# A change to a kernel

A Trainium2 kernel in raw Bass. Each change is traced through the code before it is run; then its result is given, and at the end why.

## The inputs

From the reference program:

~~~python
D_MODEL = 1024
BATCH = 1
SEQ = 256
DEPTH = 4
N_MIXERS = 3
SB_HEADS = 16
SB_HEAD_DIM = D_MODEL // SB_HEADS
SB_BLOCK = 128
SSD_EXPAND = 2
SSD_D_INNER = SSD_EXPAND * D_MODEL
SSD_HEAD_DIM = 64
SSD_HEADS = SSD_D_INNER // SSD_HEAD_DIM
SSD_GROUPS = 8
SSD_HPG = SSD_HEADS // SSD_GROUPS
SSD_STATE = 128
SSD_CONV = 4
SSD_CHUNK = 128
SSD_CONV_DIM = SSD_D_INNER + 2 * SSD_GROUPS * SSD_STATE
SSD_IN_DIM = SSD_D_INNER + SSD_CONV_DIM + SSD_HEADS
SSD_NORM_GROUP = SSD_D_INNER // SSD_GROUPS
SC_WIDTH = 3
D_FF = 2816
RMS_EPS = 1e-6
N_SB_LAYERS = (DEPTH + 2) // 3
N_SSD_LAYERS = (DEPTH + 1) // 3
N_SC_LAYERS = DEPTH // 3
kernel_name = "hybrid_sb_ssd_shortconv_macaron"
_drawn_inputs = setup_inputs
def setup_inputs(seed: int = 0) -> dict:
    key = jax.random.key(seed)
    ks = jax.random.split(key, 24)
    f32 = jnp.float32
    def wn(k, shape, fan_in):
        return jax.random.normal(k, shape, f32) * (fan_in ** -0.5)
    def gain(k, shape):
        return 1.0 + 0.01 * jax.random.normal(k, shape, f32)
    dt0 = jnp.exp(jax.random.uniform(ks[14], (N_SSD_LAYERS, SSD_HEADS), f32)
                  * (np.log(0.1) - np.log(0.001)) + np.log(0.001))
    dt_bias = dt0 + jnp.log(-jnp.expm1(-dt0))
    return {
        "x": jax.random.normal(ks[0], (BATCH, SEQ, D_MODEL), f32),
        "ffn1_norm": gain(ks[1], (DEPTH, D_MODEL)),
        "ffn1_w_gu": wn(ks[2], (DEPTH, D_MODEL, 2 * D_FF), D_MODEL),
        "ffn1_w_down": wn(ks[3], (DEPTH, D_FF, D_MODEL), D_FF),
        "mix_norm": gain(ks[4], (DEPTH, D_MODEL)),
        "ffn2_norm": gain(ks[5], (DEPTH, D_MODEL)),
        "ffn2_w_gu": wn(ks[6], (DEPTH, D_MODEL, 2 * D_FF), D_MODEL),
        "ffn2_w_down": wn(ks[7], (DEPTH, D_FF, D_MODEL), D_FF),
        "sb_w_qkv": wn(ks[8], (N_SB_LAYERS, D_MODEL, 3 * D_MODEL), D_MODEL),
        "sb_w_o": wn(ks[9], (N_SB_LAYERS, D_MODEL, D_MODEL), D_MODEL),
        "ssd_w_in": wn(ks[10], (N_SSD_LAYERS, D_MODEL, SSD_IN_DIM), D_MODEL),
        "ssd_conv_w": wn(ks[11], (N_SSD_LAYERS, SSD_CONV, SSD_CONV_DIM), SSD_CONV),
        "ssd_conv_b": 0.01 * jax.random.normal(ks[12], (N_SSD_LAYERS, SSD_CONV_DIM), f32),
        "ssd_dt_bias": dt_bias,
        "ssd_a_log": jnp.log(jax.random.uniform(ks[15], (N_SSD_LAYERS, SSD_HEADS), f32, 1.0, 16.0)),
        "ssd_d": gain(ks[16], (N_SSD_LAYERS, SSD_HEADS)),
        "ssd_norm": gain(ks[17], (N_SSD_LAYERS, SSD_D_INNER)),
        "ssd_w_out": wn(ks[18], (N_SSD_LAYERS, SSD_D_INNER, D_MODEL), SSD_D_INNER),
        "sc_w_in": wn(ks[19], (N_SC_LAYERS, D_MODEL, 3 * D_MODEL), D_MODEL),
        "sc_conv_w": wn(ks[20], (N_SC_LAYERS, SC_WIDTH, D_MODEL), SC_WIDTH),
        "sc_w_out": wn(ks[21], (N_SC_LAYERS, D_MODEL, D_MODEL), D_MODEL),
        "final_norm": gain(ks[22], (D_MODEL,)),
    }
def setup_inputs(seed=0):
    import zlib
    import numpy as np
    out = dict(_drawn_inputs(seed))
    spreads = {}
    factors = {'ffn1_norm': 5.483,
     'mix_norm': 2.973,
     'ffn2_norm': 7.427,
     'ssd_conv_b': 26.811,
     'ssd_d': 64.0,
     'ssd_norm': 56.256,
     'final_norm': 31.819}
    for name, (base, spread) in spreads.items():
        noise = np.random.default_rng([zlib.crc32(name.encode()), seed]).standard_normal(out[name].shape)
        drawn = base * np.exp(spread * noise) if base else spread * noise
        out[name] = __import__('jax').numpy.asarray(drawn.astype(out[name].dtype))
    for name, factor in factors.items():
        out[name] = (out[name] * factor).astype(out[name].dtype)
    return out
~~~

## The kernel

This version passes the check below. Parts that the changes do not touch are left out, as marked.

~~~python
from contextlib import ExitStack
import concourse.bass as bass
from concourse import mybir
F32 = mybir.dt.float32
F32R = mybir.dt.float32r
ACT = mybir.ActivationFunctionType
ALU = mybir.AluOpType
P = 128
SEQ, D, DFF = 256, 1024, 2816
HALVES = SEQ // P
KD = D // P
NB = D // 512
QUARTERS = NB * HALVES
EPS = 1e-6
HEADS, HEAD_DIM = 16, 64
HEADS_PER_J = 4
SSD_IN, SSD_INNER, SSD_G, SSD_HPG, SSD_P, SSD_N = 6176, 2048, 8, 4, 64, 128
# ... lines 18 to 20 left out
ARENA = 16000
LOG_EXP_SET = 6
BLOCK = 2048
# ... lines 24 to 63 left out
PHASES = [("ffn", 0, 0), ("attention", 0, 0), ("ffn", 0, 1),
# ... lines 65 to 68 left out
def build_trunk(nc, x, ffn1_norm, ffn1_w_gu, ffn1_w_down, mix_norm, ffn2_norm, ffn2_w_gu,
# ... lines 70 to 72 left out
    base, total = [], 0
# ... lines 74 to 78 left out
    def nth(kind, p):
        return sum(1 for k, _, _ in PHASES[:p] if k == kind)
    def before(p, **per_phase):
        return sum(per_phase.get(k, 0) for k, _, _ in PHASES[:p])
    def rows_before(p):
        return before(p, attention=1, ssd=1, conv=1)
    def raw_base(p):
        return before(p, ssd=3 * SSD_G, conv=2 * KD)
    def chan_base(p):
        return before(p, ssd=4 * SSD_G, conv=KD)
    def tap_base(p):
        return before(p, ssd=3 * 4 * SSD_G, conv=SC_W * KD)
    def tap_count(p, g, c, i):
        return tap_base(p) + 12 * g + 6 * (c // 2) + 2 * (i - 1) + c % 2 + 1
# ... lines 93 to 101 stand in the diff
        bounds = (0, 0, 2, 5, 9, 12, 16)
        return list(range(bounds[i], bounds[i + 1]))
    def out_blocks(kind):
        return {"attention": (12, 2), "ssd": (25, 4), "conv": (16, 2)}[kind]
    def rows(w, r0, nr, c0, nc_):
        return w[r0:r0 + nr * P, c0:c0 + nc_].rearrange("(k p) c -> p k c", p=P)
    def mixer_block(kind, index, i):
        if kind == "attention":
# ... lines 110 to 119 left out
        if kind == "ssd":
# ... lines 121 to 132 left out
            kq, n = divmod(i - 25, NB)
# ... lines 134 to 139 left out
        kh, n = divmod(i - 16, NB)
# ... lines 141 to 186 left out
    with ctx:
        ctx.enter_context(nc.allow_non_contiguous_dma(reason="parameter rows"))
        def sb(name, shape, dt=F32):
            return ctx.enter_context(nc.sbuf_tensor(name, shape, dt))
        def sem(name):
            return ctx.enter_context(nc.semaphore(name))
# ... lines 193 to 196 left out
        xt_hi = sb("xt_hi", [P, KD, SEQ], F32R)
        xt_lo = sb("xt_lo", [P, KD, SEQ], F32R)
        mt_hi = sb("mt_hi", [P, 2 * KD, SEQ], F32R)
        mt_lo = sb("mt_lo", [P, 2 * KD, SEQ], F32R)
# ... lines 201 to 215 left out
        rstd_row = sb("rstd_row", [P, SEQ])
        neg_half = sb("neg_half", [P, 2])
        arena = sb("arena", [P, ARENA])
        FFN_SLOTS = STAGE_SLOTS - SSD_STAGE_SLOTS
        TOP = ARENA - FFN_SLOTS * BLOCK
        stage += [arena[:, TOP + BLOCK * i:TOP + BLOCK * (i + 1)] for i in range(FFN_SLOTS)]
        used = [0]
        def area(n, fresh=False):
            if fresh:
                used[0] = 0
            v = arena[:, used[0]:used[0] + n]
            used[0] += n
            assert used[0] <= ARENA, used[0]
            return v
        xg = area(QUARTERS * 512, True).rearrange("p (i c) -> p i c", i=QUARTERS)
        xn = area(HALVES * D).rearrange("p (h c) -> p h c", h=HALVES)
        squares = area(QUARTERS * 512).rearrange("p (i c) -> p i c", i=QUARTERS)
        sg, hid = squares[:, 0:2, :], squares[:, 2:4, :]
        p1 = area(512)
        p5 = area(512)
        p57 = area(512)
        p16 = area(512)
        assert used[0] + 3 * P + D <= TOP
# ... lines 239 to 253 stand in the diff
            "p (c g r l) -> p c g r l", g=SSD_G, c=2, r=SSD_HPG)
        z_sb = area(HALVES * SSD_INNER).rearrange("p (h c) -> p h c", h=HALVES)
        chan = area(4 * SEQ).rearrange("p (c t) -> p c t", c=4)
        xdt = area(2 * 256).rearrange("p (h c) -> p h c", h=2)
        xd = area(2 * 256).rearrange("p (h c) -> p h c", h=2)
        x_end = area(256)
        h_prev = x_end
        b_tok = area(P)
        cb = area(2 * P).rearrange("p (c l) -> p c l", c=2)
        y_sb = area(2 * 256).rearrange("p (h c) -> p h c", h=2)
# ... lines 264 to 285 left out
        yss = sb("yss", [P, 2])
        yms = sb("yms", [P, 4])
        yrstd = sb("yrstd", [P, 2])
        bank = [ctx.enter_context(nc.psum_tensor(f"bank{i}", [P, 512], F32)) for i in range(8)]
        up = bank[4:6]
        tb = bank[6:8]
        z_bank = bank[4:7]
        def acc(i):
            return bank[i]
        stage_in = [sem(f"stage_in{i}") for i in range(STAGE_SLOTS)]
        hi_done = sem("hi_done")
        lo_done = sem("lo_done")
        block_used = sem("block_used")
        x_in = [sem(f"x_in{n}") for n in range(NB)]
# ... lines 300 to 313 left out
        diag_done = sem("diag_done")
        xs_scaled = sem("xs_scaled")
        xs2_hi_done = sem("xs2_hi_done")
        xs2_lo_done = sem("xs2_lo_done")
# ... lines 318 to 323 left out
        xt_lo_done = sem("xt_lo_done")
# ... lines 325 to 338 left out
        mt_ps = sem("mt_ps")
        mt_src = sem("mt_src")
        mt_hi_done = sem("mt_hi_done")
        mt_lo_done = sem("mt_lo_done")
# ... lines 343 to 346 left out
        xd_done = sem("xd_done")
        z_silu = sem("z_silu")
        v_ps, v_done = sem("v_ps"), sem("v_done")
        qk_ps, qk_done = sem("qk_ps"), sem("qk_done")
# ... lines 351 to 356 stand in the diff
        acum_t_done, seg_out = sem("acum_t_done"), sem("seg_out")
        seg_in = [sem(f"seg_in{q}") for q in range(4)]
        zz_ps, zz_done = sem("zz_ps"), sem("zz_done")
        raw_ps, tap_first, tap_done, chan_done = sem("raw_ps"), sem("tap_first"), sem("tap_done"), sem("chan_done")
# ... lines 361 to 371 left out
        def acc_wait(eng, p, i):
            kind = PHASES[p][0]
            if i == 3:
                eng.wait_ge(block_used, base[p + 1])
            elif kind == "ffn":
                eng.wait_ge(acc_ready, before(p, ffn=3, attention=2, ssd=2, conv=2) + i + 1)
            elif i == 1:
                eng.wait_ge(block_used, base[p + 1] - 1)
            else:
                eng.wait_ge(acc_ready, before(p, ffn=3, attention=2, ssd=2, conv=2) + i // 2 + 1)
# ... lines 382 to 398 left out
        CBIAS = YNORM + SSD_INNER // P
        SCTAPS = CBIAS + SSD_CONV_DIM // P
        @block.sync
        def _(sp):
# ... lines 403 to 414 left out
            def load(m):
# ... lines 416 to 421 left out
                dst, done = stage[slot], stage_in[slot]
# ... lines 423 to 460 left out
        def _(pool):
            pool.memset(ident[:, :], 0.0).then_inc(const_zero, 1)
            pool.wait_ge(const_zero, 1)
            pool.affine_select(out=ident[:, :], in_=ident[:, :], compare_op=ALU.not_equal, fill=1.0,
                               base=0, pattern=[[-1, P]], channel_multiplier=1).then_inc(const_done, 1)
# ... lines 466 to 473 left out
            pool.affine_select(out=upper[:, :], in_=upper[:, :], compare_op=ALU.is_ge, fill=0.0,
                               base=0, pattern=[[1, P]], channel_multiplier=-1).then_inc(const_done, 1)
            pool.affine_select(out=neg_lower[:, :], in_=neg_lower[:, :], compare_op=ALU.is_ge, fill=0.0,
                               base=0, pattern=[[-1, P]], channel_multiplier=1).then_inc(const_done, 1)
            pool.affine_select(out=keep[:, :], in_=keep[:, :], compare_op=ALU.is_gt, fill=0.0,
                               base=0, pattern=[[1, P]], channel_multiplier=-1).then_inc(const_done, 1)
            pool.affine_select(out=bar[:, :], in_=bar[:, :], compare_op=ALU.is_gt, fill=-1e30,
                               base=0, pattern=[[1, P]], channel_multiplier=-1).then_inc(const_done, 1)
# ... lines 482 to 484 left out
            def root(mean, t, result, step_sem, first, done, scale):
                pool.tensor_scalar(t[:, 2:4], mean, scale, EPS, ALU.mult, ALU.add).then_inc(step_sem, 1)
                pool.wait_ge(step_sem, first)
                pool.tensor_tensor(result, t[:, 2:4], neg_half[:, :], ALU.pow).then_inc(done, 1)
            def phase_rstd(p):
                pool.wait_ge(sq_done, QUARTERS * (p + 1))
                pool.tensor_tensor(ms[:, 0:2], ss[:, 0:2], ss[:, 2:4], ALU.add).then_inc(rms_step, 1)
                pool.wait_ge(rms_step, 2 * p + 1)
                root(ms[:, 0:2], ms, rstd[:, :], rms_step, 2 * p + 2, rstd_done, 1.0 / D)
# ... lines 494 to 496 left out
                if PHASES[p][0] == "ffn":
                    pool.tensor_scalar(half_rstd[:, :], rstd[:, :], 0.5, None, ALU.mult).then_inc(half_done, 1)
                    return
                if rows_before(p) >= 1:
                    pool.wait_ge(row_ps, rows_before(p))
# ... lines 502 to 507 stand in the diff
                for u in range(N_UNITS):
                    if UNITS[u] != "S":
                        continue
                    b22 = rows(w_gu, 512, 4, unit_col(u), 512)
                    other, to = home[p, u, "B12"][0], home[p, u, "B11"][0]
                    pool.wait_ge(w_summed, 2 * sums_before(nth("ffn", p), u) + SUM_STEP["A1"])
                    pool.dma_start(stage[other][:, :].rearrange("p (k c) -> p k c", k=4), b22,
                                   accum_op=ALU.add).then_inc(a3_in, 16)
                    pool.wait_ge(lo_done, base[p] + FFN_ORDER.index((u, "A1")) + 1)
                    pool.dma_start(stage[to][:, :].rearrange("p (k c) -> p k c", k=4), b22,
                                   accum_op=ALU.add).then_inc(a2_in, 16)
            for p in range(n_phases + 1):
                phase_rstd(p)
                if p < n_phases and PHASES[p][0] == "ffn":
                    weight_sums(p)
                if p < n_phases and PHASES[p][0] == "ssd":
                    def y_root(g):
                        pool.wait_ge(y_act, 2 * (g + 1))
                        root(yss[:, :], yms, yrstd[:, :], y_pool, g + 1, y_rstd, 1.0 / (SSD_INNER // SSD_G))
                    pool.wait_ge(xs2_lo_done, QUARTERS)
                    pool.wait_ge(acum_t_done, 1)
# ... lines 529 to 534 stand in the diff
                    for g in range(SSD_G):
                        if g >= 1:
                            y_root(g - 1)
                        pool.wait_ge(tok_dve, 2 * g + 1)
                        pool.wait_ge(decay_done, SSD_G + g + 1)
                        for c in range(2):
                            d = decay[:, c, g, :, :]
                            pool.tensor_tensor(d, d, cb[:, c:c + 1, :].to_broadcast([P, SSD_HPG, P]),
                                               ALU.mult).then_inc(wdec_done, 1)
                    y_root(SSD_G - 1)
        @block.scalar
        def _(act):
            def split(n):
                if n >= total:
                    return
                s, q, c = slot_of[n], n % SPLIT_SLOTS, block_columns(n)
                p = max(r for r in range(n_phases) if base[r] <= n)
                u, name = FFN_ORDER[n - base[p]] if PHASES[p][0] == "ffn" else (0, None)
                sums = sums_before(nth("ffn", p), u)
                if name in SUM_STEP:
                    act.wait_ge(w_summed, len(SUM_STEP) * sums + SUM_STEP[name])
                elif name == "A2":
                    act.wait_ge(a2_in, 16 * (sums + 1))
                elif name == "A3":
                    act.wait_ge(a3_in, 16 * (sums + 1))
                else:
                    act.wait_ge(stage_in[s], loaded[n])
                if n >= SPLIT_SLOTS:
                    act.wait_ge(block_used, n - SPLIT_SLOTS + 1)
                act.activation(w_hi[q][:, 0:c], stage[s][:, 0:c], ACT.Copy).then_inc(hi_done, 1)
# ... lines 565 to 600 left out
            def ffn(p):
                f, b0 = nth("ffn", p), base[p]
                def silu(u, i, cols, source):
                    if u == 0:
                        act.wait_ge(rstd_done, p + 1)
                    for h in range(HALVES):
# ... lines 607 to 609 left out
                        act.activation(sg[:, h, 0:cols], source(h), ACT.Silu,
                                       scale=rstd[:, h:h + 1]).then_inc(silu_done, 1)
# ... lines 612 to 648 left out
                for i in range(len(FFN_ORDER)):
                    if i == 2 and p == 0:
                        act.wait_ge(par_ps, 2)
                        act.activation(par[:, N_NORM:], tb[0][:, 0:N_TAP + N_REST], ACT.Copy).then_inc(par_sb, 1)
# ... lines 653 to 659 left out
            def attention(p):
# ... lines 661 to 665 left out
                act.add_instruction(mybir.InstLoadActFuncSet(
                    act_func_set_id=LOG_EXP_SET, name=nc.get_next_instruction_name(),
                    engine=mybir.EngineType.Activation))
                for n in range(NB):
                    for h in range(HALVES):
                        if h == 0:
# ... lines 672 to 701 stand in the diff
                        act.activation(sp_hi[:, h % 3, :], softplus[:, h % 2, :], ACT.Copy).then_inc(sp_hi_done, 1)
# ... lines 703 to 725 stand in the diff
                    act.activation(acum[:, :], tb[1][:, 0:CH], ACT.Copy).then_inc(dt_act, 1)
                    act.wait_ge(dt_act, 5)
                    act.activation(e_off[:, :], acum[:, SSD_HEADS:CH], ACT.Exp).then_inc(dt_act, 1)
                    act.wait_ge(dt_dve, 10)
                    act.activation(to_end[:, :], dts[:, 7, 0:SSD_HEADS], ACT.Exp).then_inc(dt_act, 1)
                def z_copy(n, halves=(0, 1)):
                    for h in halves:
                        if h == 0:
                            act.wait_ge(zz_ps, n + 1)
                        else:
                            act.wait_ge(block_used, b0 + 2 * n + 3)
                        act.activation(z_sb[:, h, 512 * n:512 * (n + 1)], up[h][:, :], ACT.Copy,
                                       scale=rstd[:, h:h + 1]).then_inc(zz_done, 1)
                def decay_exp(s):
                    act.wait_ge(seg_done, SSD_HPG * (s + 1))
                    d = decay[:, s // SSD_G, s % SSD_G, :, :]
                    act.activation(d, d, ACT.Exp).then_inc(decay_done, 1)
                z_copy(0, (0,))
                act.wait_ge(dt_dve, 1)
                act.activation(dts[:, 1, :], dts[:, 0, :], ACT.Abs).then_inc(dt_act, 1)
                act.wait_ge(dt_act, 1)
                act.activation(dts[:, 2, :], dts[:, 1, :], ACT.Exp, scale=-1.0).then_inc(dt_act, 1)
                act.wait_ge(dt_act, 2)
                act.activation(dts[:, 3, :], dts[:, 2, :], ACT.Ln, bias=1.0).then_inc(dt_act, 1)
                act.wait_ge(bc_in, 48)
                act.activation(dts[:, 8, 0:SSD_HEADS], a_log_bc[:, :], ACT.Exp).then_inc(dt_act, 1)
# ... lines 752 to 761 left out
                def conv_first(g, c):
# ... lines 763 to 770 left out
                    act.activation(chan[:, c, :], bank[c][:, 0:SEQ], ACT.Identity,
                                   bias=par[:, CBIAS + k:CBIAS + k + 1], scale=par[:, t:t + 1]).then_inc(tap_first, 1)
# ... lines 773 to 790 left out
                def y_hi(g):
                    act.wait_ge(mt_ps, mtp_base(p) + g + 1)
                    for c in range(2):
                        k = YNORM + 2 * g + c
                        last = act.activation(mt_hi[:, 2 * g + c, :], up[0][:, c * SEQ:(c + 1) * SEQ], ACT.Copy,
                                              scale=par[:, k:k + 1])
# ... lines 797 to 854 left out
        def _(dve):
            def split(n):
                if n >= total:
                    return
                s, q, c = slot_of[n], n % SPLIT_SLOTS, block_columns(n)
                dve.wait_ge(hi_done, n + 1)
                dve.tensor_tensor(w_lo[q][:, 0:c], stage[s][:, 0:c], w_hi[q][:, 0:c].bitcast(F32),
                                  ALU.subtract).then_inc(lo_done, 1)
# ... lines 863 to 916 left out
            def ffn(p):
# ... lines 918 to 968 left out
                def released(u, name, i):
# ... lines 970 to 976 left out
                    elif name == "B21":
                        dve.wait_ge(block_used, b0 + i + 1)
# ... lines 979 to 983 left out
                    elif name == "A4":
                        dve.wait_ge(block_used, b0 + i + 1)
# ... lines 986 to 995 left out
                for i in range(len(FFN_ORDER)):
# ... lines 997 to 1002 left out
                    if i + 2 < len(FFN_ORDER):
# ... lines 1004 to 1006 left out
                        elif name == "A3" and not BY_DMA:
                            weight_sum(u, "A2")
                        elif name == "B21":
                            weight_sum(u, "A4")
                    if i == 2 and N_SUMS:
                        x_sums_lo()
            def attention(p):
                a, b0 = nth("attention", p), base[p]
                for i in range(2, 8):
                    split(b0 + i)
                def qk_scale(j, c):
                    if c < 3:
# ... lines 1019 to 1039 stand in the diff
                for j in range(4):
                    split(b0 + 8 + 2 * j)
# ... lines 1042 to 1049 stand in the diff
                        if h >= 2:
# ... lines 1051 to 1057 stand in the diff
                                          ALU.mult).then_inc(sp_masked, 1)
                        dve.wait_ge(sp_hi_done, H + 1)
                        dve.tensor_tensor(sp_lo[:, h % 3, :], softplus[:, h % 2, :], sp_hi[:, h % 3, :].bitcast(F32),
                                          ALU.subtract).then_inc(sp_done, 1)
                        if m == 2 and j < 3:
# ... lines 1063 to 1071 stand in the diff
            def ssd(p):
                b0 = base[p]
                split(b0 + 2)
                row = lambda k: dts[:, k, :]
                both = lambda v: v.unsqueeze(1).to_broadcast([P, 2, SSD_HEADS])
                pair = lambda v: v.rearrange("p (c h) -> p c h", c=2)
                dve.wait_ge(row_done, rows_before(p) + 1)
                for i in range(QUARTERS):
                    h = i % 2
# ... lines 1081 to 1095 stand in the diff
                for h in range(HALVES):
                    cols = slice(SSD_HEADS * h, SSD_HEADS * (h + 1))
                    mm = dve.scalar_tensor_tensor(row(0)[:, cols], bank[1][:, cols], rstd[:, h:h + 1], dt_bias_bc[:, :],
                                                  ALU.mult, ALU.add)
                mm.then_inc(dt_dve, 1)
                dve.wait_ge(dt_act, 3)
                chain(dt_dve, 2, dve.tensor_scalar(row(4), row(2), 1.0, None, ALU.add))
                chain(dt_dve, 3, dve.tensor_scalar(row(5), row(4), 1.0, None, ALU.subtract))
                chain(dt_dve, 4, dve.tensor_tensor(row(1), row(2), row(5), ALU.subtract))
# ... lines 1105 to 1109 left out
                dve.scalar_tensor_tensor(pair(row(0)), pair(row(6)), -1.0, both(dts[:, 8, 0:SSD_HEADS]),
                                         ALU.mult, ALU.mult).then_inc(dt_dve, 1)
# ... lines 1112 to 1114 left out
                dve.tensor_tensor(dta_lo[:, :], row(0), dta_hi[:, :].bitcast(F32), ALU.subtract).then_inc(dta_split, 1)
                def segments(s):
                    c, g = divmod(s, SSD_G)
                    dve.wait_ge(seg_in[2 * c + g // 4], 16)
                    for r in range(SSD_HPG):
                        col = SSD_HEADS * c + SSD_HPG * g + r
                        dve.tensor_scalar(decay[:, c, g, r, :], decay[:, c, g, r, :],
                                          acum[:, col:col + 1], 0.0, ALU.subtract, ALU.min).then_inc(seg_done, 1)
                split(b0 + 4)
# ... lines 1124 to 1129 stand in the diff
                        segments(s)
                    split(b0 + 6 + i)
                def taps(g, c0):
                    for i in range(1, SSD_CONV):
                        for c in (c0, c0 + 1):
# ... lines 1135 to 1139 left out
                            dve.scalar_tensor_tensor(chan[:, c, i:SEQ], bank[c][:, 0:SEQ - i], par[:, t:t + 1],
                                                     chan[:, c, i:SEQ], ALU.mult, ALU.add).then_inc(tap_done, 1)
                def heads(v):
                    return v.rearrange("p (r d) -> p r d", r=SSD_HPG)
                def y_rows(g):
# ... lines 1145 to 1147 left out
                    dve.tensor_tensor(y_sb[:, 0, :], up[0][:, 0:256], xd[:, 0, :], ALU.add).then_inc(y_step, 1)
                    dve.tensor_tensor(heads(y_sb[:, 1, :]), heads(up[1][:, 256:512]),
                                      by_column(e_off[:, h0:h0 + SSD_HPG], SSD_P), ALU.mult).then_inc(y_step, 1)
# ... lines 1151 to 1153 left out
                    dve.tensor_tensor(y_sb[:, :, :], y_sb[:, :, :], z_sb[:, :, 256 * g:256 * (g + 1)],
                                      ALU.mult).then_inc(y_step, 1)
                def y_lo(g):
                    dve.wait_ge(mt_hi_done, mt_base(p) + g + 1)
# ... lines 1158 to 1162 left out
                    last.then_inc(mt_lo_done, 1)
# ... lines 1164 to 1245 left out
        def _(pe):
            PASSES = ((0, 0), (0, 1), (1, 0))
# ... lines 1248 to 1253 left out
            def w_stationary(out_, x_, w, passes, start, stop):
                for a, b in passes:
                    mm = pe.matmul(out_, w[b], x_[a], start=start and (a, b) == (0, 0), stop=stop and (a, b) == (1, 0),
                                   skip_group_check=True)
# ... lines 1258 to 1296 left out
            def ffn(p):
# ... lines 1298 to 1315 left out
                def first_block(n, kh):
                    for passes in parts_of(True):
                        for h in range(HALVES):
# ... lines 1319 to 1322 left out
                            for k in range(4):
                                mm = x_stationary(bank[4 + h][:, :], x_pair(4 * kh + k, h * P, P), w_pair(n, 512 * k, 512),
                                                  passes, start=kh == 0 and k == 0, stop=kh == 1 and k == 3)
# ... lines 1326 to 1412 left out
            def out_part(p, kq, nb, h, ks=range(4)):
                kind = PHASES[p][0]
                first, nk = out_blocks(kind)
                n, i = base[p] + first + NB * kq + nb, 2 * nb + h
# ... lines 1417 to 1423 stand in the diff
                    t = (slice(None), 4 * kq + k, slice(h * P, (h + 1) * P))
                    mm = x_stationary(acc(i)[:, :], (mt_hi[t], mt_lo[t]), w_pair(n, 512 * k, 512), PASSES,
                                      start=kq == 0 and k == 0, stop=kq == nk - 1 and k == 3)
                if ks[-1] < 3:
                    return
                if h == 1:
                    mm.then_inc(block_used, 1)
                elif kq == nk - 1:
                    mm.then_inc(acc_ready, 1)
                if kq == nk - 1:
                    entry_early(p + 1, i)
            def out_projection(p, from_kq=0):
                for kq in range(from_kq, out_blocks(PHASES[p][0])[1]):
                    for nb in range(NB):
                        for h in range(HALVES):
                            out_part(p, kq, nb, h)
            def by_channel(n, kh, c, width, out_, signal, passes=PASSES):
                for k in range(4):
                    mm = w_stationary(out_, x_pair(4 * kh + k), w_pair(n, width * k + P * c, P), passes,
                                      start=kh == 0 and k == 0, stop=kh == 1 and k == 3)
                if signal is not None:
                    mm.then_inc(signal, 1)
            def attention(p):
                a, b0 = nth("attention", p), base[p]
                for nb in range(NB):
                    for kh in range(2):
                        n = b0 + 2 * nb + kh
                        block_in(n)
                        if nb == 0:
                            pe.wait_ge(xt_hi_done, QUARTERS * p + 2 * kh + 2)
                        else:
                            pe.wait_ge(row_done, rows_before(p) + 1)
                        for passes in parts_of(nb == 0):
                            if passes == PASSES[2:]:
                                pe.wait_ge(xt_lo_done, QUARTERS * p + 2 * kh + 2)
                            for h in range(HALVES):
# ... lines 1460 to 1465 left out
                                if nb == 0 and kh == 0 and h == 0 and PASSES[0] in passes:
                                    entry_last(p)
                        mm.then_inc(block_used, 1)
                        if nb == 0 and kh == 0:
                            rstd_to_row(p)
                def qk_slice(j, s):
                    kh, c = divmod(s, 4)
                    n = b0 + 4 + 2 * j + kh
                    if c == 0:
                        block_in(n)
                    if kh == 0 and j >= 1:
                        pe.wait_ge(qk_done, 4 * (4 * a + j - 1) + c + 1)
                    by_channel(n, kh, c, 512, bank[c][:, 0:SEQ],
                               block_used if c == 3 else (qk_ps if kh == 1 else None))
                def scores(h):
                    j, m = divmod(h, HEADS_PER_J)
                    H = HEADS * a + h
                    pe.wait_ge(qk_done, 4 * (4 * a + j + 1))
                    if h >= 3:
                        pe.wait_ge(log_att_done, H - 2)
                    elif h == 0:
# ... lines 1487 to 1494 stand in the diff
                              skip_group_check=True).then_inc(z_ps, 1)
                def cumulate(h):
                    H = HEADS * a + h
# ... lines 1498 to 1500 left out
                    z = z_bank[h % 3]
                    for part in (sp_hi, sp_lo):
                        pe.matmul(z[:, 0:SEQ + P], neg_lower_r[:, :], part[:, h % 3, :], start=False, stop=True,
                                  skip_group_check=True)
                    for part in (sp_hi, sp_lo):
                        mm = pe.matmul(z[:, P:SEQ], neg_ones_r[:, :], part[:, h % 3, SEQ:SEQ + P], start=False, stop=True,
                                       skip_group_check=True)
                    mm.then_inc(cum_ps, 1)
# ... lines 1509 to 1526 stand in the diff
                        kq, i, ks = (0, e // 2, range(2 * (e % 2), 2 * (e % 2) + 2)) if e < 8 else (1, e - 8, range(2))
                        if kq == 0:
                            pe.wait_ge(qk_done, 4 * (4 * a + 3) + i + 1)
                        out_part(p, kq, i // 2, i % 2, ks)
                for s in range(8):
                    qk_slice(0, s)
                for h in range(HEADS):
                    j, m = divmod(h, HEADS_PER_J)
                    if j < 3:
                        qk_slice(j + 1, 2 * m)
# ... lines 1537 to 1555 left out
            def ssd(p):
# ... lines 1557 to 1560 left out
                def dt_block():
                    block_in(b0 + 1)
                    pe.wait_ge(xt_lo_done, QUARTERS * (p + 1))
# ... lines 1564 to 1567 left out
                    mm.then_inc(block_used, 1)
# ... lines 1569 to 1584 left out
                for nb in range(4):
                    for kh in range(2):
# ... lines 1587 to 1590 left out
                        for passes in parts_of(n == b0):
                            for h in range(HALVES):
# ... lines 1593 to 1598 left out
                                for k in range(4):
                                    mm = x_stationary(up[h][:, :], z_pair(4 * kh + k, h), w_pair(n, 512 * k, 512),
                                                      passes, start=kh == 0 and k == 0, stop=kh == 1 and k == 3)
# ... lines 1602 to 1754 left out
~~~

## The check

Each version is built for the chip and then run in the instruction-level simulator with its race detector on. The run must end, and the outputs must be finite and agree with the reference within bounds. A version can fail by a data race, a semaphore race, a deadlock, NaN or inf, wrong values, a read of memory that it has not written, or a refusal by the build. The simulator fills memory that was never written with NaN and refuses most reads of bytes that still belong to an earlier tile.

## Change 1, to the kernel above

~~~diff
--- before.py
+++ after.py
@@ -93,9 +93,9 @@
     def src_base(p):
         return before(p, conv=KD)
     def mt_base(p):
-        return before(p, attention=4, ssd=SSD_G, conv=KD)
+        return before(p, attention=KD, ssd=SSD_G, conv=KD)
     def mtp_base(p):
-        return before(p, attention=4, ssd=SSD_G)
+        return before(p, attention=KD, ssd=SSD_G)
     def ssd_chunk(g, c):
         return (2 * g, 2 * g + 1, SSD_INNER // P + g, SSD_INNER // P + SSD_G + g)[c]
     def sets_beside(i):
@@ -239,15 +239,13 @@
         x_sum = xn.rearrange("p h (s c) -> p (h s) c", s=2)
         par_rows = area(3 * P).rearrange("p (t c) -> p t c", t=3)
         final_gain = area(D)
-        v_sb = area(HALVES * D, True).rearrange("p (h c) -> p h c", h=HALVES)
+        v_sb = area(HALVES * 2 * D, True).rearrange("p (h c) -> p h c", h=HALVES)
         q_t = area(2 * 2 * SEQ).rearrange("p (b c t) -> p b c t", b=2, c=2)
-        k_t = area(2 * 2 * SEQ).rearrange("p (b c t) -> p b c t", b=2, c=2)
-        z_abs = area(2 * 384).rearrange("p (b c) -> p b c", b=2)
-        z_exp = area(2 * 384).rearrange("p (b c) -> p b c", b=2)
-        z_ln = area(2 * 384).rearrange("p (b c) -> p b c", b=2)
+        k_t = area(2 * 4 * SEQ).rearrange("p (b c e t) -> p b c e t", b=2, c=2, e=2)
+        z_soft = area(2 * 384).rearrange("p (b c) -> p b c", b=2)
         softplus = area(2 * 384).rearrange("p (b c) -> p b c", b=2)
-        log_att = area(2 * 384).rearrange("p (b c) -> p b c", b=2)
         att = area(2 * 384).rearrange("p (b c) -> p b c", b=2)
+        assert used[0] <= TOP
         CH = 2 * SSD_HEADS
         seg_rows = nc.dram_tensor("seg_rows", (CH, P), F32).ap()
         decay = area(SSD_G * 2 * SSD_HPG * P, True).rearrange(
@@ -351,6 +349,7 @@
         z_ps, abs_done, exp_done, ln_done = sem("z_ps"), sem("abs_done"), sem("exp_done"), sem("ln_done")
         sp_step, sp_masked, sp_hi_done, sp_done = sem("sp_step"), sem("sp_masked"), sem("sp_hi_done"), sem("sp_done")
         const_rounded = sem("const_rounded")
+        padded = sem("padded")
         cum_ps, log_att_done, att_done = sem("cum_ps"), sem("log_att_done"), sem("att_done")
         dt_act, dt_dve = sem("dt_act"), sem("dt_dve")
         cum2_ps, seg_done, decay_done = sem("cum2_ps"), sem("seg_done"), sem("decay_done")
@@ -502,6 +501,14 @@
                 for h in range(HALVES):
                     pool.tensor_scalar(rstd_diag[:, h, :], ident[:, :], rstd[:, h:h + 1], None,
                                        ALU.mult).then_inc(diag_done, 1)
+                if PHASES[p][0] == "attention":
+                    pool.wait_ge(xt_lo_done, QUARTERS * (p + 1))
+                    pool.wait_ge(diag_done, 2 * rows_before(p) + 2)
+                    n_pad = 3 * nth("attention", p)
+                    pool.memset(k_t.rearrange("p b c e t -> p (b c e t)"), 0.0).then_inc(padded, 1)
+                    for h in range(HALVES):
+                        pool.wait_ge(padded, n_pad + h + 1)
+                        pool.memset(v_sb[:, h, :].rearrange("p (q s) -> p q s", s=256)[:, :, 64:192], 0.0).then_inc(padded, 1)
             def weight_sums(p):
                 _, layer, index = PHASES[p]
                 w_gu = (ffn1_w_gu, ffn2_w_gu)[index][layer]
@@ -529,6 +536,8 @@
                     pool.dma_start(seg_rows, acum_t[:, :]).then_inc(seg_out, 16)
                     pool.wait_ge(seg_out, 16)
                     for q in range(4):
+                        if q >= 1:
+                            pool.wait_ge(block_used, base[p] + 4 + q)
                         rows_ = seg_rows[16 * q:16 * (q + 1), :].rearrange("(a h) l -> a (h l)", a=1)
                         pool.dma_start(decay[:, q // 2, 4 * (q % 2):4 * (q % 2 + 1), :, :].rearrange("p g r l -> p (g r l)"),
                                        rows_.to_broadcast([P, 16 * P])).then_inc(seg_in[q], 16)
@@ -672,30 +681,31 @@
                             act.wait_ge(v_ps, NB * a + n + 1)
                         else:
                             act.wait_ge(block_used, b0 + 2 * n + 2)
-                        act.activation(v_sb[:, h, 512 * n:512 * (n + 1)], bank[4 + 2 * n + h][:, :],
+                        act.activation(v_sb[:, h, D * n:D * (n + 1)].rearrange("p (q s c) -> p q s c", q=4, s=4)[:, :, 0:4:3, :],
+                                       bank[4 + 2 * n + h][:, :].rearrange("p (q e c) -> p q e c", q=4, e=2),
                                        ACT.Copy, scale=rstd[:, h:h + 1]).then_inc(v_done, 1)
                     split(b0 + 4 + 2 * n)
                     split(b0 + 5 + 2 * n)
                 def attend(h):
                     act.wait_ge(log_att_done, HEADS * a + h + 1)
-                    act.activation(att[:, h % 2, :], log_att[:, h % 2, :], ACT.Exp).then_inc(att_done, 1)
-                def o_hi(j):
-                    act.wait_ge(mt_ps, mtp_base(p) + j + 1)
-                    act.activation(mt_hi[:, 2 * j:2 * j + 2, :], tb[1][:, :].rearrange("p (j t) -> p j t", j=2),
+                    act.activation(att[:, h % 2, :], att[:, h % 2, :], ACT.Exp).then_inc(att_done, 1)
+                def o_hi(pair):
+                    act.wait_ge(mt_ps, mtp_base(p) + pair + 1)
+                    act.activation(mt_hi[:, pair, :], tb[1][:, SEQ * (pair % 2):SEQ * (pair % 2 + 1)],
                                    ACT.Copy).then_inc(mt_hi_done, 1)
                 for j in range(4):
                     split(b0 + 8 + 2 * j)
                     for m in range(HEADS_PER_J):
                         h = HEADS_PER_J * j + m
                         H = HEADS * a + h
-                        if j >= 1 and m == 3:
-                            o_hi(j - 1)
+                        if h >= 5 and h % 2:
+                            o_hi((h - 5) // 2)
                         act.wait_ge(z_ps, H + 1)
-                        act.activation(z_abs[:, h % 2, :], z_bank[h % 3][:, 0:384], ACT.Abs).then_inc(abs_done, 1)
+                        act.activation(z_soft[:, h % 2, :], z_bank[h % 3][:, 0:384], ACT.Abs).then_inc(abs_done, 1)
                         act.wait_ge(abs_done, H + 1)
-                        act.activation(z_exp[:, h % 2, :], z_abs[:, h % 2, :], ACT.Exp, scale=-1.0).then_inc(exp_done, 1)
+                        act.activation(z_soft[:, h % 2, :], z_soft[:, h % 2, :], ACT.Exp, scale=-1.0).then_inc(exp_done, 1)
                         act.wait_ge(exp_done, H + 1)
-                        act.activation(z_ln[:, h % 2, :], z_exp[:, h % 2, :], ACT.Ln, bias=1.0).then_inc(ln_done, 1)
+                        act.activation(z_soft[:, h % 2, :], z_soft[:, h % 2, :], ACT.Ln, bias=1.0).then_inc(ln_done, 1)
                         if h >= 2:
                             attend(h - 2)
                         act.wait_ge(sp_masked, H + 1)
@@ -703,23 +713,24 @@
                         if m == (1 if j < 3 else 3):
                             split(b0 + 9 + 2 * j)
                 attend(HEADS - 2)
+                o_hi(6)
+                split(b0 + 16)
                 attend(HEADS - 1)
-                o_hi(3)
-                for i in (16, 17):
-                    split(b0 + i)
+                o_hi(7)
+                split(b0 + 17)
             def ssd(p):
                 b0 = base[p]
                 split(b0 + 2)
                 rstd_row_copy(p)
+                split(b0 + 3)
+                act.add_instruction(mybir.InstLoadActFuncSet(
+                    act_func_set_id=LOG_EXP_SET, name=nc.get_next_instruction_name(),
+                    engine=mybir.EngineType.Activation))
                 for i in range(QUARTERS):
                     h, n = i % 2, i // 2
                     act.wait_ge(xs_scaled, i + 1)
                     act.activation(xt_hi[:, 4 * n:4 * (n + 1), h * P:(h + 1) * P],
                                    xg[:, i, :].rearrange("p (k t) -> p k t", k=4), ACT.Copy).then_inc(xs2_hi_done, 1)
-                split(b0 + 3)
-                act.add_instruction(mybir.InstLoadActFuncSet(
-                    act_func_set_id=LOG_EXP_SET, name=nc.get_next_instruction_name(),
-                    engine=mybir.EngineType.Activation))
                 def small_vectors():
                     act.wait_ge(cum2_ps, 1)
                     act.activation(acum_t[:, :], tb[0][0:CH, 0:P], ACT.Copy).then_inc(acum_t_done, 1)
@@ -1019,21 +1030,28 @@
                         dve.wait_ge(qk_ps, 3 * (4 * a + j) + c + 1)
                     else:
                         dve.wait_ge(block_used, b0 + 4 + 2 * j + 2)
-                    dst = (q_t if c < 2 else k_t)[:, j % 2, c % 2, :]
-                    dve.scalar_tensor_tensor(dst, bank[c][:, 0:SEQ], HEAD_DIM ** -0.5 if c < 2 else 1.0,
-                                             rstd_row[:, :], ALU.mult, ALU.mult).then_inc(qk_done, 1)
+                    if c < 2:
+                        dve.scalar_tensor_tensor(q_t[:, j % 2, c, :], bank[c][:, 0:SEQ], HEAD_DIM ** -0.5,
+                                                 rstd_row[:, :], ALU.mult, ALU.mult).then_inc(qk_done, 1)
+                        return
+                    if j == 0:
+                        dve.wait_ge(padded, 3 * a + 1)
+                    for e in range(2):
+                        r = slice(HEAD_DIM * e, HEAD_DIM * (e + 1))
+                        mm = dve.tensor_tensor(k_t[r, j % 2, c % 2, e, :], bank[c][r, 0:SEQ], rstd_row[r, :], ALU.mult)
+                    mm.then_inc(qk_done, 1)
                 def weigh(h):
                     dve.wait_ge(cum_ps, HEADS * a + h + 1)
-                    e = log_att[:, h % 2, :].rearrange("p (b c) -> p b c", b=3)
+                    e = att[:, h % 2, :].rearrange("p (b c) -> p b c", b=3)
                     z = z_bank[h % 3][:, 0:384].rearrange("p (b c) -> p b c", b=3)
                     dve.scalar_tensor_tensor(e[:, 0:3:2, :], z[:, 0:3:2, :], 0.0,
                                              bar[:, :].unsqueeze(1).to_broadcast([P, 2, P]), ALU.min, ALU.add)\
                        .then_inc(sp_step, 1)
                     dve.tensor_scalar(e[:, 1, :], z[:, 1, :], 0.0, None, ALU.min).then_inc(log_att_done, 1)
-                def o_lo(j):
-                    dve.wait_ge(mt_hi_done, mt_base(p) + j + 1)
-                    dve.tensor_tensor(mt_lo[:, 2 * j:2 * j + 2, :], tb[1][:, :].rearrange("p (j t) -> p j t", j=2),
-                                      mt_hi[:, 2 * j:2 * j + 2, :].bitcast(F32), ALU.subtract).then_inc(mt_lo_done, 1)
+                def o_lo(pair):
+                    dve.wait_ge(mt_hi_done, mt_base(p) + pair + 1)
+                    dve.tensor_tensor(mt_lo[:, pair, :], tb[1][:, SEQ * (pair % 2):SEQ * (pair % 2 + 1)],
+                                      mt_hi[:, pair, :].bitcast(F32), ALU.subtract).then_inc(mt_lo_done, 1)
                 dve.wait_ge(row_done, rows_before(p) + 1)
                 for c in range(4):
                     qk_scale(0, c)
@@ -1042,8 +1060,8 @@
                     for m in range(HEADS_PER_J):
                         h = HEADS_PER_J * j + m
                         H = HEADS * a + h
-                        if j >= 1 and m == 3:
-                            o_lo(j - 1)
+                        if h >= 5 and h % 2:
+                            o_lo((h - 5) // 2)
                         if j < 3 and m >= 2:
                             qk_scale(j + 1, 2 * m - 4)
                             qk_scale(j + 1, 2 * m - 3)
@@ -1051,7 +1069,7 @@
                             weigh(h - 2)
                         dve.wait_ge(ln_done, H + 1)
                         dve.scalar_tensor_tensor(softplus[:, h % 2, :], z_bank[h % 3][:, 0:384], 0.0,
-                                                 z_ln[:, h % 2, :], ALU.max, ALU.add).then_inc(sp_step, 1)
+                                                 z_soft[:, h % 2, :], ALU.max, ALU.add).then_inc(sp_step, 1)
                         dve.wait_ge(sp_step, HEADS * 2 * a + h + 1 + max(0, h - 1))
                         diag = softplus[:, h % 2, :].rearrange("p (b c) -> p b c", b=3)[:, 0:3:2, :]
                         dve.tensor_tensor(diag, diag, keep[:, :].unsqueeze(1).to_broadcast([P, 2, P]),
@@ -1063,9 +1081,10 @@
                             split(b0 + 9 + 2 * j)
                 weigh(HEADS - 2)
                 split(b0 + 15)
+                o_lo(6)
                 weigh(HEADS - 1)
-                o_lo(3)
                 split(b0 + 16)
+                o_lo(7)
             def chain(semaphore, value, instruction):
                 instruction.then_inc(semaphore, 1)
                 dve.wait_ge(semaphore, value)
@@ -1081,15 +1100,9 @@
                     x4 = xg[:, i, :].rearrange("p (k t) -> p k t", k=4)
                     dve.tensor_tensor(x4, x4, rstd_row[:, h * P:(h + 1) * P].unsqueeze(1).to_broadcast([P, 4, P]),
                                       ALU.mult).then_inc(xs_scaled, 1)
-                for i in range(QUARTERS):
-                    h, n = i % 2, i // 2
-                    t = (slice(None), slice(4 * n, 4 * (n + 1)), slice(h * P, (h + 1) * P))
-                    dve.wait_ge(xs2_hi_done, i + 1)
-                    dve.tensor_tensor(xt_lo[t], xg[:, i, :].rearrange("p (k t) -> p k t", k=4),
-                                      xt_hi[t].bitcast(F32), ALU.subtract).then_inc(xs2_lo_done, 1)
-                split(b0 + 3)
                 dve.wait_ge(block_used, b0 + 2)
                 dve.tensor_copy(dt_chan, bank[0][0:SSD_HEADS, 0:SEQ]).then_inc(dt_copied, 1)
+                split(b0 + 3)
                 dve.wait_ge(rstd_done, p + 1)
                 dve.wait_ge(bc_in, 48)
                 dve.wait_ge(dt_turned, 1)
@@ -1124,6 +1137,12 @@
                 dve.wait_ge(dt_act, 5)
                 dve.tensor_tensor(dts[:, 7, 0:SSD_HEADS], tb[1][:, CH:CH + SSD_HEADS],
                                   acum[:, 0:SSD_HEADS], ALU.subtract).then_inc(dt_dve, 1)
+                for i in range(QUARTERS):
+                    h, n = i % 2, i // 2
+                    t = (slice(None), slice(4 * n, 4 * (n + 1)), slice(h * P, (h + 1) * P))
+                    dve.wait_ge(xs2_hi_done, i + 1)
+                    dve.tensor_tensor(xt_lo[t], xg[:, i, :].rearrange("p (k t) -> p k t", k=4),
+                                      xt_hi[t].bitcast(F32), ALU.subtract).then_inc(xs2_lo_done, 1)
                 split(b0 + 5)
                 for i in range(6):
                     for s in sets_beside(i):
@@ -1417,7 +1436,7 @@
                 if h == 0 and ks[0] == 0:
                     block_in(n)
                 if h == 0 and kind == "attention":
-                    pe.wait_ge(mt_lo_done, mt_base(p) + 2 * kq + ks[-1] // 2 + 1)
+                    pe.wait_ge(mt_lo_done, mt_base(p) + 4 * kq + ks[-1] + 1)
                 elif h == 0 and ks[0] == 0:
                     pe.wait_ge(mt_lo_done, mt_base(p) + (4 if kind == "conv" else 2) * (kq + 1))
                 for k in ks:
@@ -1487,8 +1506,9 @@
                         pe.wait_ge(v_done, 4 * a + 2)
                     elif h == 2:
                         pe.wait_ge(v_done, 4 * a + 3)
-                    r = HEAD_DIM * (m % 2)
-                    kk, qq = k_t[r:r + HEAD_DIM, j % 2, m // 2, :], q_t[r:r + HEAD_DIM, j % 2, m // 2, :]
+                    if h == 0:
+                        pe.wait_ge(padded, 3 * (a + 1))
+                    kk, qq = k_t[:, j % 2, m // 2, m % 2, :], q_t[:, j % 2, m // 2, :]
                     z = z_bank[h % 3]
                     pe.matmul(z[:, 0:SEQ], kk[:, 0:P], qq, start=True, stop=True, skip_group_check=True)
                     pe.matmul(z[:, SEQ:SEQ + P], kk[:, P:SEQ], qq[:, P:SEQ], start=False, stop=True,
@@ -1509,18 +1529,17 @@
                 def values(h):
                     j, m = divmod(h, HEADS_PER_J)
                     pe.wait_ge(att_done, HEADS * a + h + 1)
-                    if m == 0:
+                    pair = h // 2
+                    if h == 0:
                         pe.wait_ge(v_done, 4 * (a + 1))
-                        if j >= 1:
-                            pe.wait_ge(mt_lo_done, mt_base(p) + j)
+                    if h % 2 == 0 and pair >= 2:
+                        pe.wait_ge(mt_lo_done, mt_base(p) + pair - 1)
                     w = att[:, h % 2, :]
-                    v = lambda kb: v_sb[:, kb, h * HEAD_DIM:(h + 1) * HEAD_DIM]
-                    r, c = HEAD_DIM * (m % 2), SEQ * (m // 2)
-                    o = tb[1][r:r + HEAD_DIM, :]
-                    pe.matmul(o[:, c:c + SEQ], v(0), w[:, 0:SEQ], start=True, stop=True, skip_group_check=True)
-                    mm = pe.matmul(o[:, c + P:c + SEQ], v(1), w[:, SEQ:SEQ + P], start=False, stop=True,
-                                   skip_group_check=True)
-                    if m == HEADS_PER_J - 1:
+                    v = lambda kb: v_sb[:, kb, P * h:P * (h + 1)]
+                    o = tb[1][:, SEQ * (pair % 2):SEQ * (pair % 2 + 1)]
+                    pe.matmul(o[:, 0:SEQ], v(0), w[:, 0:SEQ], start=h % 2 == 0, stop=True, skip_group_check=True)
+                    mm = pe.matmul(o[:, P:SEQ], v(1), w[:, SEQ:SEQ + P], start=False, stop=True, skip_group_check=True)
+                    if h % 2:
                         mm.then_inc(mt_ps, 1)
                 def fill(parts):
                     for e in parts:
~~~

### Trace

1. The diff in order.
 - `mt_base`, `mtp_base`: attention counts 8, was 4.
 - Arena: `v_sb` 4096 floats, `k_t` 2048, `z_soft` replaces three buffers, `att` absorbs `log_att`.
 - New semaphore `padded`. Pool zeroes `k_t` and the middle of `v_sb`.
 - Pool seg DMAs wait on `block_used`.
 - Act: `v_sb` copy strided, `attend` in place, `o_hi(pair)`, tail order, ssd split and table load moved.
 - DVE: `qk_scale` by half, `weigh` into `att`, `o_lo(pair)`, tail order, ssd `xs2_lo` moved.
 - PE: `out_part` wait, `scores` on 128 rows, `values` accumulating pairs in `tb[1]`.

2. Counts. `o_hi` runs for pairs 0 to 5 at h=5,7,...,15, then 6 and 7: eight increments. `mm.then_inc(mt_ps, 1)` fires for odd h: eight. Both match KD=8. `out_part` waits for base + 4kq + ks[-1] + 1: ks=(0,1) gives 2, ks=(2,3) gives 4, kq=1 with range(2) gives 6. Those are pairs through 1, 3 and 5, lowered at DVE h=7, 11, 15, the steps at which the old j groups were ready. Counts close.

3. Space. 4096+1024+2048+3*768 = 9472 floats. The earlier assert needs 8192+384+1024 = 9600 <= TOP, so the new assert holds.

4. Overlay. `k_t` covers floats 5120-7168 (squares, p1, p5), and `v_sb` covers xg and xn. Pool has waited for `sq_done`, then `xt_lo_done, QUARTERS * (p + 1)`, the last DVE read of xg. Earlier ffn work on DVE precedes that on its FIFO queue. The Act copies into `v_sb` follow matmuls gated by the same `xt_lo_done`. Readers of xn in left-out lines are not visible.

5. Padding shapes. The copy splits 1024 into q=4, s=4, c=64 and picks s=0 and 3; the source is 4x2x64. The memset takes 64:192 of each 256, so s=1,2. Head 0 is [V,0], head 1 is [0,V]. Bytes are disjoint from the copy. `k_t` rows of the other head are zero, so the 128-row contraction keeps the right score. DVE waits `padded, 3 * a + 1` before writing `k_t`; PE waits 3(a+1) before `scores(0)`, covering both `v_sb` halves. Slices start at partitions 0 and 64 for all operands. Legal and initialised.

6. Accumulation in `tb[1]`. Even h starts with `start=True` over 256 columns; the second matmul and the odd head add. The start flag clears bits for the whole bank, as the Trainium skill's PSUM page states, but the other pair's half has already been fully accumulated, so its data stands. Values are right in isolation.

7. `z_soft` reuse. Abs(h) overwrites the buffer that DVE read for softplus(h-2). Act's step h-1 waited for `sp_masked` of h-1, later on DVE than that read. Ordered.

8. `att` reuse. Does `weigh(h)` overwrite what `values(h-2)` still reads? `weigh(h)` waits for cumulate(h), and its preceding DVE step waited on ln of h+1, hence scores(h+1). Safety needs `values(h-2)` ahead of one of those on PE. The PE calling order lies in left-out lines 1537-1555, so this stays open. The old write by `attend(h)` had the later z_ps(h+2) wait as well, so the margin has shrunk.

9. The `tb[1]` bank. Formerly `values` at m==0 waited for the previous group's `mt_lo_done`, so no PE write stood beside a read. Now the wait is `if h % 2 == 0 and pair >= 2: pe.wait_ge(mt_lo_done, mt_base(p) + pair - 1)`.
 - Pair 1 (h=2) has no wait at all. Pair 2 waits for pair 0, pair 7 for pair 5.
 - So pair k may be written while pair k-1 is read in the other 1 KiB of the same 2 KiB bank 7, on the same four quadrants.

10. Does another chain close it? First trip: `values(2)` needs `att_done` 3, from `attend(2)` at Act h=4, ahead of `o_hi(0)` at Act h=5. `o_hi(0)` needs only mt_ps 1 from `values(1)`. It would be ordered only if PE issued `values(2)` behind cumulate(5), which needs `sp_hi` of 5. That order is unseen.
 - `values(3)` is ordered: it needs `attend(3)`, behind `weigh(3)`, behind `o_lo(0)`.
 - Middle trip: `values(8)` waits for pairs through 2; `o_hi(3)` sits at Act h=11, `attend(8)` at h=10. Same shape.

11. The last trips are visible without that order. Act's tail is `attend(HEADS - 2)`, `o_hi(6)`, split, `attend(HEADS - 1)`. `o_hi(6)` waits for `values(13)`. `values(14)` waits for `attend(14)` and for `mt_lo_done` of pair 5. `attend(14)` precedes `o_hi(6)`, and cumulate(15) depends only on Act's loop step 15, also before `o_hi(6)`. `o_lo(6)` follows `weigh(14)` on DVE and gates only `weigh(15)`. Thus neither read of pair 6 in `tb[1]` columns 0:256 is ordered before the PE write of `values(14)` into 256:512. An unseen `out_part` needing pair 6 before `values(14)` would order them, but the visible fills use only pairs 0 to 5.

12. Is that a fault at disjoint columns? The PSUM page says a TensorE write and a ScalarE or VectorE read on one bank and quadrant collide even at disjoint columns, and calls for guarding by bank. Act starts `o_hi(6)` right behind `attend(14)`, the event that also releases `values(14)`, so real overlap is likely.

13. `o_hi(k+1)` against `o_lo(k)`: Act's `sp_masked` at step h follows `o_lo` on DVE; at the tail `attend(15)` needs `weigh(15)`, behind `o_lo(6)`. Closed.

14. ssd. Seg DMAs q=1,2,3 wait for block_used b0+5, +6, +7. Set 4 is in i=2, set 8 in i=3, set 12 in i=5; the needed splits b0+4, b0+5, b0+6 stand earlier on DVE. No cycle in printed lines. `xs2_lo` moved behind dt_act 5 while xg lies under `decay`; Pool's `xs2_lo_done, QUARTERS` wait still precedes the DMAs. PE's consumer of xs2 is left out, but z is scaled at evacuation, which suggests raw x there.

15. Ranking: the same-bank access in `tb[1]` comes first, visible at the tail and probably already at `values(2)`. The unseen `att` order is second and is also a data race. A pass would need the left-out PE lines to order these accesses. The forecast is a PSUM bank conflict.

Verdict before the run: it fails with a data race (chance of passing: 35 in 100).

### Result

The version failed with a data race.

~~~text
PsumBankConflict: PSUM bank conflict (core 0): Activation READ(bank7) and the earlier PE WRITE(bank7) both use PSUM bank 7, partitions 0-31, and nothing orders them: the earlier instruction is PE instruction #1207 and engine Activation is only synchronized with PE instructions through #1175.
Prior Instruction I-8672 :  PE Matmult out=[dt.float32@bank7_set+384:[[512, 128], [1, 128]]] in=[dt.float32@arena_set+8960:[[16000, 128], [1, 128]], dt.float32@arena_set+2304:[[16000, 128], [1, 128]]] start_tensor_calc=False stop_tensor_calc=True tile_size=(128, 128) tile_position=(0, 0) 
Current Instruction I-1597 : ACT Activation wait:S[mt_ps]>=1 out=[dt.float32r@mt_hi_set:[[4096, 128], [1, 256]]] in=[dt.float32@bank7_set:[[512, 128], [1, 256]], 0, 1, 0] func=ActivationFunctionType.Copy  update:S[mt_hi_done]++1
~~~

## Trying a fix

Steps 9 to 11 found it. Offset 384 in `bank7`, with arena operands 8960 and 2304, is the second matmul of `values(2)`; `mt_ps` >= 1 marks `o_hi(0)`. The wait must cover the previous pair, `pair` increments beyond `mt_base(p)`, for every pair from 1.

~~~diff
--- before.py
+++ after.py
@@ -1533,6 +1533,6 @@
                     if h == 0:
                         pe.wait_ge(v_done, 4 * (a + 1))
-                    if h % 2 == 0 and pair >= 2:
-                        pe.wait_ge(mt_lo_done, mt_base(p) + pair - 1)
+                    if h % 2 == 0 and pair >= 1:
+                        pe.wait_ge(mt_lo_done, mt_base(p) + pair)
                     w = att[:, h % 2, :]
                     v = lambda kb: v_sb[:, kb, P * h:P * (h + 1)]
~~~

`o_lo` of the previous pair follows its `o_hi`, so one wait covers both reads of `bank7`. A new cycle is the risk: `values(h)` now waits for DVE step h+3, but the passing kernel did that at h=4, 8 and 12, and the tail needs only `values(13)`. `weigh(2)` ran without complaint before the reported write, which favours the `att` order. Hidden faults in the moved ssd work remain the main doubt. Chance of passing: 68 in 100.

The patched version passed the check.

The pass confirms the wait, and that it and the moved ssd work build no cycle; the patched version was not run on a chip. It cures the fault: both reads of a pair end before PE writes the next. It gives up their overlap and keeps the hand-over by pairs. The forecast's "the tail needs only `values(13)`" is false: `o_lo(6)` also stands behind `weigh(14)` and `split(b0 + 15)`. No other printed place needs mending.

## Why change 1 failed

The deciding rule goes by bank and quadrant: two engines there, unordered, conflict even at disjoint columns, as the Trainium skill's PSUM page states. Before the change four heads were handed over at once, and the next group's m==0 waited for `mt_lo_done`, so both readers had finished. A chip is exposed: overlap raises `PSUM_COLLISION` and can spoil reads (not run).

The trace in hindsight. The forecast was right. Steps 9 and 10 decided it, naming `values(2)` against `o_hi(0)`. Step 9, "has no wait at all": `att_done` 3 is awaited; only `mt_lo_done` is missing. Step 10, "ordered only if PE issued `values(2)` behind cumulate(5)": `scores(6)` would order it too, since its fourth `log_att_done` comes from `weigh(3)`, which follows `o_lo(0)`. Step 11, "gates only `weigh(15)`": `o_lo(6)` also precedes `split(b0 + 16)` and `o_lo(7)`. Step 11, "depends only on Act's loop step 15": cumulate also reads `sp_lo`, from DVE. The result settles that `values(2)` was unordered.

Step 8 left the `att` order open for every head, but for odd h from 3 the printed code closes it: on DVE an `o_lo` that needs `values(h-2)`, through `mt_hi_done` and `mt_ps`, stands before `weigh(h)`. For even h the doubt rested on left-out PE order; the patched version keeps that code and no race was reported. Step 14's PE consumer was a guess. The tail pair was not named by the message.

To carry over. When a hand-over from PSUM is made finer so that two units share one bank and quadrant, check that each TensorE write is ordered against both engines' reads of the neighbouring unit, not just of its own columns.
